# A change to a kernel

A Trainium2 kernel in Tile for eight cores. Each change is traced through the code before it is run; then its result is given, and at the end why.

## The inputs

From the reference program:

~~~python
D_MODEL = 1024
BATCH = 1
SEQ = 512
DEPTH = 1
N_META = 16
CHUNK = 64
PAD = CHUNK - N_META
M_HEADS = 4
R_HEADS = 4
HEAD_DIM = D_MODEL // (M_HEADS + R_HEADS)
M_WIDTH = M_HEADS * HEAD_DIM
R_WIDTH = R_HEADS * HEAD_DIM
MIX_WIDTH = M_WIDTH + R_WIDTH
PROJ_WIDTH = 4 * M_WIDTH + 4 * R_WIDTH + 2 * M_HEADS
PEER_HEADS = 8
PEER_KEYS = 128
PEER_EXPERTS = PEER_KEYS * PEER_KEYS
PEER_TOPK = 16
PEER_QDIM = 256
PEER_TOKEN_BLOCK = 256
ROPE_BASE = 10000.0
EPS = 1e-6
kernel_name = "hymba_mlstm_retnet_peer_block"
F32 = jnp.float32
_drawn_inputs = setup_float32
def setup_float32(seed: int = 0) -> dict:
    key = jax.random.key(0)
    ks = jax.random.split(key, 16)
    nrm = jax.random.normal
    x = nrm(ks[0], (BATCH, SEQ, D_MODEL), F32)
    meta_tokens = nrm(ks[1], (N_META, D_MODEL), F32)
    norm1_w = 1.0 + 0.01 * nrm(ks[2], (DEPTH, D_MODEL), F32)
    w_in = nrm(ks[3], (DEPTH, D_MODEL, PROJ_WIDTH), F32) * D_MODEL ** -0.5
    i_bias = 0.1 * nrm(ks[4], (DEPTH, M_HEADS), F32)
    f_bias = jnp.linspace(3.0, 6.0, M_HEADS, dtype=F32)[None, :] + 0.01 * nrm(ks[5], (DEPTH, M_HEADS), F32)
    gate_bias = jnp.concatenate([i_bias, f_bias], axis=-1)
    m_norm_w = 1.0 + 0.01 * nrm(ks[6], (DEPTH, M_WIDTH), F32)
    r_norm_w = 1.0 + 0.01 * nrm(ks[7], (DEPTH, R_WIDTH), F32)
    w_out = nrm(ks[8], (DEPTH, MIX_WIDTH, D_MODEL), F32) * MIX_WIDTH ** -0.5
    norm2_w = 1.0 + 0.01 * nrm(ks[9], (DEPTH, D_MODEL), F32)
    peer_w_query = nrm(ks[10], (DEPTH, D_MODEL, PEER_HEADS * PEER_QDIM), F32) * D_MODEL ** -0.5
    peer_sub_keys = nrm(ks[11], (DEPTH, 2, PEER_KEYS, PEER_QDIM // 2), F32) * (PEER_QDIM // 2) ** -0.5
    peer_w_down = nrm(ks[12], (DEPTH, PEER_EXPERTS, D_MODEL), F32) * D_MODEL ** -0.5
    peer_w_up = nrm(ks[13], (DEPTH, PEER_EXPERTS, D_MODEL), F32) * PEER_HEADS ** -0.5
    final_norm_w = 1.0 + 0.01 * nrm(ks[14], (D_MODEL,), F32)
    return {"x": x, "meta_tokens": meta_tokens, "norm1_w": norm1_w, "w_in": w_in,
            "gate_bias": gate_bias, "m_norm_w": m_norm_w, "r_norm_w": r_norm_w, "w_out": w_out,
            "norm2_w": norm2_w, "peer_w_query": peer_w_query, "peer_sub_keys": peer_sub_keys,
            "peer_w_down": peer_w_down, "peer_w_up": peer_w_up, "final_norm_w": final_norm_w}
def setup_float32(seed=0):
    import zlib
    import numpy as np
    out = dict(_drawn_inputs(seed))
    spreads = {}
    factors = {'m_norm_w': 23.843, 'r_norm_w': 41.726, 'norm2_w': 21.29, 'final_norm_w': 33.123}
    for name, (base, spread) in spreads.items():
        noise = np.random.default_rng([zlib.crc32(name.encode()), seed]).standard_normal(out[name].shape)
        drawn = base * np.exp(spread * noise) if base else spread * noise
        out[name] = __import__('jax').numpy.asarray(drawn.astype(out[name].dtype))
    for name, factor in factors.items():
        out[name] = (out[name] * factor).astype(out[name].dtype)
    return out
def setup_inputs():
    return {k: jnp.asarray(v).astype(jnp.bfloat16) for k, v in setup_float32(0).items()}
~~~

## The kernel

This version passes the check below. Parts that the changes do not touch are left out, as marked.

~~~python
import contextlib
import numpy as np
from concourse import mybir
import concourse.bass as bass
F32 = mybir.dt.float32
BF = mybir.dt.bfloat16
FH = mybir.dt.float16
U32 = mybir.dt.uint32
I32 = mybir.dt.int32
ALU = mybir.AluOpType
AF = mybir.ActivationFunctionType
AX = mybir.AxisListType
# ... lines 13 to 21 left out
def bc(ap, axis, n):
    shape = list(ap.shape)
    shape[axis] = n
    return ap.broadcast_to(shape)
def _cand_segments():
    segs, off = [], 0
    for k1 in range(8):
        n = 16 // (k1 + 1)
        segs.append((off, k1, n))
        off += n
    return segs, off, off + 8
def _tables():
# ... lines 34 to 38 left out
    rope = np.zeros((2, 128, 2, 528), np.float16)
    rope[0, :, 0] = 1.0
    rope[1, :, 0] = cs
    rope[1, :, 1] = sn
    core = np.zeros((8, 128, 16), np.float32)
# ... lines 44 to 52 left out
    code = np.zeros(ncand, np.int32)
    for off, k1, n in segs:
        code[off:off + n] = k1 * 16 + np.arange(n)
    code[o8:o8 + 8] = (np.arange(8) + 8) * 16
    return rope, core, np.ascontiguousarray(np.broadcast_to(code[None, :], (128, ncand)))
def kernel(tc, ins, outs):
    nc = tc.nc
    out = outs[0]
    V, S, G, T = nc.vector, nc.scalar, nc.gpsimd, nc.tensor
    segs, o8, NC = _cand_segments()
    rope_np, core_np, code_np = _tables()
    d_rope = nc.inline_tensor(rope_np, name="rope_tab")
    d_core = nc.inline_tensor(core_np, name="core_tab")
    d_code = nc.inline_tensor(code_np, name="code_tab")
    pid = nc.sync.partition_id()
    m4 = pid & 4
    mix = m4 >> 2
    hd = pid & 3
# ... lines 71 to 80 stand in the diff
    def after(inst, other):
# ... lines 82 to 87 stand in the diff
        cst["cc"] = cst["cm"].__enter__()
        cst["n"] = 0
    def closed():
        cst["cm"].__exit__(None, None, None)
    def a2a(dst, src, pat, form):
        cc = cst["cc"]
        r = cc.sems[cst["n"]]
        cst["n"] += 1
        inc = cc.remote_dma_broadcast_einops(dst, src, remote_sem=r, **{form: pat})
        cc.wait_inc(r, inc, acquire=[dst])
    wdT = P0.tile([128, 8, 2048], BF, name="wdT")
    wu = P0.tile([128, 16, 1024], BF, name="wu")
    xall = [P0.tile([128, 8, 8, 32], FH, name="xall%d" % i) for i in range(2)]
    ysend = [P0.tile([128, 8, 32], FH, name="ysend%d" % i) for i in range(2)]
    yrecv = [P0.tile([128, 8, 32], FH, name="yrecv%d" % i) for i in range(2)]
    act = P0.tile([128, 2, 16, 256], BF, name="act")
    q16 = P0.tile([128, 2, 2, 256], FH, name="q16")
    wq = P0.tile([128, 8, 256], BF, name="wq")
    keysT = P0.tile([128, 1, 256], BF, name="keysT")
    coreT = P0.tile([128, 16], F32, name="coreT")
    ident32 = P0.tile([128, 128], F32, name="ident32")
    tri32 = P0.tile([128, 128], F32, name="tri32")
    ones32 = P0.tile([128, 128], F32, name="ones32")
    nmask = P0.tile([128, 128], F32, name="nmask")
    ident16 = P0.tile([128, 128], FH, name="ident16")
    perm16 = P0.tile([128, 128], FH, name="perm16")
    identb = P0.tile([128, 128], BF, name="identb")
    iok = P0.tile([128, 16, 16], FH, name="iok")
    ion = P0.tile([128, 128], I32, name="ion")
    code = P0.tile([128, NC], I32, name="code")
    h2 = [P0.tile([128, 8, 32], F32, name="h2_%d" % i) for i in range(2)]
    wrow = P0.tile([24, 128], BF, name="wrow")
    wvf = P0.tile([128, 3, 8], F32, name="wvf")
    onesb = P0.tile([128, 128], BF, name="onesb")
    isM = coreT[:, 0:1]
    isR = coreT[:, 1:2]
    V.memset(onesb[:], 1.0)
    epst = P0.tile([128, 1], F32, name="epst")
    V.memset(epst[:], EPS)
    V.memset(ones32[:], 1.0)
    G.affine_select(ident32[:], ones32[:], [[-1, 128]], ALU.is_equal, 0.0, base=0, channel_multiplier=1)
    G.affine_select(tri32[:], ones32[:], [[1, 128]], ALU.is_ge, 0.0, base=0, channel_multiplier=-1)
    G.tensor_scalar(nmask[:], tri32[:], -1.0e4, 1.0e4, ALU.mult, ALU.add)
    G.tensor_copy(ident16[:], ident32[:])
    G.tensor_copy(identb[:], ident32[:])
    G.tensor_copy(perm16[:, 0:64], ident32[:, 64:128])
    G.tensor_copy(perm16[:, 64:128], ident32[:, 0:64])
    warm = P0.tile([128, 512], BF, name="warm")
    V.memset(warm[:], 0.0)
    wbk = wps.tile([128, 512], F32, name="wbk")
    def heat(n, w=None, m=None):
        w = warm[:, 0:128] if w is None else w
        m = warm[:] if m is None else m
        for _ in range(n):
            hm = T.matmul(wbk[:, 0:m.shape[-1]], w, m, start=True, stop=True)
        return hm
    heat(24)
    P1 = tc.alloc_tile_pool(name="mixer", bufs=1)
    wo = P1.tile([128, 8, 1024], BF, name="wo")
    xmine = P1.tile([32, 2, 1024], BF, name="xmine")
    xT = P1.tile([128, 8, 528], BF, name="xT")
    w1 = P1.tile([128, 8], BF, name="w1")
    wg = P1.tile([128, 8, 8], BF, name="wg")
    wsrc = ins["w_in"][0].rearrange("(k p) c -> p k c", p=128)
    wbase = m4 * 512 + hd * 128
    nc.sync.dma_start_transpose(out=xT[:, :, 0:16], in_=ins["meta_tokens"][:, :])
    nc.sync.dma_start_transpose(out=xT[:, :, 16:528], in_=ins["x"][0])
    gb = P1.tile([128, 8], BF, name="gb")
    nc.scalar.dma_start(out=w1[:], in_=ins["norm1_w"][0].rearrange("(k p) -> p k", p=128))
    nc.scalar.dma_start(out=gb[:], in_=bc(ins["gate_bias"][0:1, :], 0, 128))
    nc.scalar.dma_start(out=wg[:], in_=wsrc[:, :, 4096:4104])
    wosrc = ins["w_out"][0].rearrange("(h p) d -> p h d", p=128)
    nc.scalar.dma_start(out=wo[:, :, 0:256], in_=wosrc[:, :, 0:256])
    S.preload_act_table_set("natural_log_exp_and_others")
    win = P1.tile([128, 8, 514], BF, name="win")
    rope = P1.tile([128, 2, 528], FH, name="rope")
    def load_win(q):
        nc.sync.dma_start(out=win[:, :, 128 * q:128 * q + 128], in_=wsrc[:, :, bass.ds(wbase + 512 * q, 128)])
    nc.sync.dma_start(out=coreT[:], in_=d_core[bass.ds(pid, 1), :, :].rearrange("o p f -> p (o f)"))
    load_win(0)
    load_win(1)
    nc.sync.dma_start(out=rope[:], in_=d_rope[bass.ds(mix, 1), :, :, :].rearrange("o p a f -> p (o a) f"))
    load_win(2)
    load_win(3)
    nw2 = P1.tile([128, 2, 128], BF, name="nw2")
# ... lines 173 to 190 stand in the diff
    for k in range(8):
        if k in (2, 6):
            G.tensor_tensor(sq[:, k, :], xT[:, k, :], xT[:, k, :], ALU.mult)
        else:
            S.activation(sq[:, k, :], xT[:, k, :], AF.Square)
        xo = V.tensor_scalar(xw[:, k, :], xT[:, k, :], wvf[:, 0, k:k + 1], None, ALU.mult)
    g4 = P1.tile([128, 8, 2, 4], F32, name="g4")
    g4o = V.tensor_tensor(g4[:], wg[:].rearrange("p k (a h) -> p k a h", a=2),
                    bc(bc(coreT[:, 8:12].unsqueeze(1).unsqueeze(1), 1, 8), 2, 2), ALU.mult)
    with nc.allow_low_precision(reason="selection of one bf16 weight"):
        V.tensor_reduce(win[:, :, 512:514], g4[:], AX.X, ALU.add)
    after(g4o, xo)
    gbs = P1.tile([128, 2, 4], F32, name="gbs")
    V.tensor_tensor(gbs[:], gb[:].rearrange("p (a h) -> p a h", a=2),
                    bc(coreT[:, 8:12].unsqueeze(1), 1, 2), ALU.mult)
    gbias = P1.tile([128, 2], F32, name="gbias")
    V.tensor_reduce(gbias[:], gbs[:], AX.X, ALU.add)
    for k in (0, 2):
        hmm = heat(3, m=xw[:, k, 0:512])
    G.iota(iok[:], [[1, 16], [0, 16]], base=0, channel_multiplier=0, allow_small_or_imprecise_dtypes=True)
    G.iota(ion[:], [[1, 128]], base=0, channel_multiplier=0)
    def tk(c):
        return (0, 16) if c == 0 else (16 + 128 * (c - 1), 128)
    ssb = bank([128, 18])
    ssum = P1.tile([128, 5], F32, name="ssum")
    V.memset(ssum[:], 1024.0)
    for c in range(5):
        o, n = tk(c)
        for k in range(8):
            smm = T.matmul(ssb[:n, c:c + 1], sq[:, k, o:o + n], onesb[:, 0:1], start=k == 0, stop=k == 7)
            if k == 0:
                after(smm, hmm)
# ... lines 223 to 225 left out
        return P1.tile([128, w], F32, name=name)
    lrs, rstd = sm("lrs"), sm("rstd")
    S.activation(lrs[:], ssum[:], AF.Ln, scale=1.0 / 1024, bias=epst[:])
    S.activation(rstd[:], lrs[:], AF.Exp, scale=-0.5)
    qT = P1.tile([128, 512], FH, name="qT")
    kT = P1.tile([128, 528], FH, name="kT")
    qr = P1.tile([128, 512], FH, name="qr")
    kr = P1.tile([128, 528], FH, name="kr")
    qb = bank([128, 512])
    for k in range(8):
        qmm = T.matmul(qb[:], win[:, k, 0:128], xw[:, k, 16:528], start=k == 0, stop=k == 7)
        if k == 0:
            after(qmm, smm)
    graw = P1.tile([128, 5, 2], F32, name="graw")
    V.memset(graw[:], 0.0)
    for c in range(5):
        o, n = tk(c)
        for k in range(8):
            gmm = T.matmul(ssb[:n, 8 + 2 * c:10 + 2 * c], xw[:, k, o:o + n], win[:, k, 512:514], start=k == 0, stop=k == 7)
            if k == 0:
                after(gmm, qmm)
    V.tensor_copy(graw[:, 1:5, :], ssb[:, 10:18].rearrange("p (c a) -> p c a", a=2))
    V.tensor_copy(graw[:16, 0, :], ssb[:16, 8:10])
    kmb = bank([128, 16])
    for k in range(8):
        kmm = T.matmul(kmb[:], win[:, k, 128:256], xw[:, k, 0:16], start=k == 0, stop=k == 7)
        if k == 0:
            after(kmm, gmm)
    kb = bank([128, 512])
    for k in range(8):
        T.matmul(kb[:], win[:, k, 128:256], xw[:, k, 16:528], start=k == 0, stop=k == 7)
    zeros = P1.tile([128, 128], F32, name="zeros")
    G.memset(zeros[:], 0.0)
    gi, ff, e1, lf, lfm = sm("gi"), sm("ff"), sm("e1"), sm("lf"), sm("lfm")
    pre, FF, u = sm("pre"), sm("FF"), sm("u")
    V.tensor_tensor(ff[:], graw[:, :, 1], rstd[:], ALU.mult)
    V.tensor_scalar(ff[:], ff[:], gbias[:, 1:2], None, ALU.add)
    V.tensor_single_scalar(e1[:], ff[:], -80.0, ALU.max)
    S.activation(e1[:], e1[:], AF.Exp, scale=-1.0)
    e1ln = S.activation(e1[:], e1[:], AF.Ln, bias=1.0)
    V.tensor_tensor(gi[:], graw[:, :, 0], rstd[:], ALU.mult)
    V.tensor_scalar(gi[:], gi[:], gbias[:, 0:1], isM, ALU.add, ALU.mult)
    V.scalar_tensor_tensor(lf[:], e1[:], -1.0, ff[:], ALU.mult, ALU.min)
    V.scalar_tensor_tensor(lf[:], lf[:], isM, coreT[:, 2:7], ALU.mult, ALU.add)
    V.memset(lfm[:], 0.0)
    V.tensor_copy(lfm[:16, 0:1], lf[:16, 0:1])
    V.tensor_copy(lfm[:, 1:5], lf[:, 1:5])
    V.tensor_tensor_scan(pre[:], lfm[:], zeros[:, 0:5], 0.0, ALU.add, ALU.add)
    V.tensor_tensor(pre[:], pre[:], lfm[:], ALU.subtract)
    fb = bank([128, 8])
    T.matmul(fb[:, 0:5], tri32[:], lfm[:], start=True, stop=False)
    fmm = T.matmul(fb[:, 0:5], ones32[:], pre[:], start=False, stop=True)
    uu = V.tensor_tensor(u[:], gi[:], fb[:, 0:5], ALU.subtract)
    dg = P1.tile([128, 5, 128], F32, name="dg")
    Mb = P1.tile([128, 512], F32, name="Mb")
# ... lines 281 to 288 stand in the diff
            if c == 0:
                T.matmul(ubm[:], ones32[:16, :], dg[:16, 0, 0:16], start=True, stop=True)
                V.tensor_reduce(m0[:], ubm[:], AX.X, ALU.max)
                V.tensor_single_scalar(m0[:], m0[:], 0.0, ALU.max)
# ... lines 293 to 318 stand in the diff
                          reason="gate chain first")
    kmc = V.tensor_copy(kr[:, 0:16], kmb[:])
    after(kmc, uu)
    rotate(qT, qr, 0, 256, 16)
    rotate(kT, kr, 0, 16, 0)
    rotate(kT, kr, 16, 272, 0)
    vt = P1.tile([128, 5, 129], FH, name="vt")
    on = P1.tile([128, 4, 128], F32, name="on")
    th = P1.tile([128, 4, 128], F32, name="th")
# ... lines 328 to 342 stand in the diff
    post = P1.tile([128, 4, 128], F32, name="post")
    V.tensor_scalar(nwr[:], nw2[:, 1, :], isR, None, ALU.mult)
    V.tensor_scalar(nwb[:], nw2[:, 0, :], isM, None, ALU.mult)
    onw = P1.tile([128, 4, 128], F32, name="onw")
    mcol, emr = sm("mcol", 4), sm("emr", 4)
# ... lines 348 to 373 stand in the diff
    hh = P1.tile([128, 4, 128], F32, name="hh")
    den, dneg = sm("den", 4), sm("dneg", 4)
    bst = P1.tile([128, 4, 6], F32, name="bst")
    mv = P1.tile([128, 4, 2], F32, name="mv")
# ... lines 378 to 515 stand in the diff
            for k in range(8):
                mm(b[:], wq[:, k, 128 * p:128 * p + 128], xall[hf][:, :, k, :], start=k == 0, stop=k == 7)
            S.copy(q16[:, hf, p, :].rearrange("p (g r t) -> p r g t", g=2, r=8), b[:].rearrange("p r (g t) -> p r g t", g=2))
        fence()
    def down(hf, *es_):
        for e in es_:
            b = bank([128, 2, 256], tag="dn")
            for i in range(2):
                for k in range(8):
                    mm(b[:, i, :].rearrange("p (r f) -> p r f", r=8), wdT[:, k, 128 * (e + i):128 * (e + i) + 128],
                             xall[hf][:, :, k, :], start=k == 0, stop=k == 7)
# ... lines 527 to 541 stand in the diff
                mm(b[:, i, p, :], q16[:, hf, p, 128 * i:128 * i + 128], keysT[:, 0, 128 * p:128 * p + 128], start=True, stop=True)
        op = V.scalar_tensor_tensor(scp[:].rearrange("p t a n -> p (t a) n"),
                               b[:].rearrange("p t a n -> p (t a) n").bitcast(I32), -128,
# ... lines 545 to 550 stand in the diff
        scr = [rp.tile([128, 128], F32, name="scr%d" % i) for i in range(4)]
        for t in range(2):
            for p in range(2):
                vm_ = V.max(s16[:, t, p, 0:8], scf[:, t, p, :])
                if gate is not None and t + p == 2:
                    after(vm_, gate)
        for t in range(2):
            for p in range(2):
                V.match_replace(scr[2 * t + p][:], s16[:, t, p, 0:8], scf[:, t, p, :], -3.0e38)
        for t in range(2):
            for p in range(2):
                V.max(s16[:, t, p, 8:16], scr[2 * t + p][:])
        ii = rp.tile([128, 2, 2, 16], I32, name="ii")
        ih = rp.tile([128, 2, 2, 16], FH, name="ih")
        cand = rp.tile([128, 2, NC], F32, name="cand")
        for off, k1, n in segs:
            V.tensor_tensor(cand[:, :, off:off + n], bc(s16[:, :, 0, k1:k1 + 1], 2, n), s16[:, :, 1, 0:n], ALU.add)
        V.tensor_tensor(cand[:, :, o8:o8 + 8], s16[:, :, 0, 8:16], bc(s16[:, :, 1, 0:1], 2, 8), ALU.add)
        V.tensor_single_scalar(ii[:], s16[:].bitcast(I32), 127, ALU.bitwise_and)
        V.tensor_copy(ih[:], ii[:])
        ci = cand[:].bitcast(I32)
        V.scalar_tensor_tensor(ci, ci, -256, bc(code[:].unsqueeze(1), 1, 2), ALU.bitwise_and, ALU.bitwise_or)
        top = rp.tile([128, 2, 16], F32, name="top")
        scr2 = [rp.tile([128, NC], F32, name="scrb%d" % i) for i in range(2)]
# ... lines 575 to 580 left out
        kk = rp.tile([128, 2, 2, 16], I32, name="kk")
        kf = rp.tile([128, 2, 2, 16], FH, name="kf")
        ti = top[:].bitcast(I32)
# ... lines 584 to 586 left out
        ex = rp.tile([128, 2, 16], F32, name="ex")
        zz = rp.tile([128, 2], F32, name="zz")
        V.tensor_tensor(ex[:], top[:], bc(top[:, :, 0:1], 2, 16), ALU.subtract)
        xe = S.activation(ex[:], ex[:], AF.Exp)
        for o in behind:
            after(xe, o)
        trip = rp.tile([128, 3, 2, 16], FH, name="trip")
        eq = rp.tile([128, 2, 2, 16, 16], FH, name="eq")
        for a in range(2):
            V.tensor_tensor(eq[:, a], bc(kf[:, a].unsqueeze(2), 2, 16), bc(iok[:].unsqueeze(1), 1, 2), ALU.is_equal)
        for a in range(2):
            V.tensor_tensor(eq[:, a], eq[:, a], bc(ih[:, :, a, :].unsqueeze(3), 3, 16), ALU.mult)
        with nc.allow_low_precision(reason="sum of one nonzero small integer"):
            for a in range(2):
                V.tensor_reduce(trip[:, a], eq[:, a].rearrange("p t k s -> p t s k"), AX.X, ALU.add)
        V.tensor_reduce(zz[:], ex[:], AX.X, ALU.add)
        V.reciprocal(zz[:], zz[:])
        V.tensor_tensor(trip[:, 2], ex[:], bc(zz[:].unsqueeze(2), 2, 16), ALU.mult)
        return trip
    def rout_send(trip, hold=False):
        rsend = rp.tile([16, 8, 3, 32], FH, name="rsend")
        rrecv = rrecvs[0 if hold else 1]
        for a in range(3):
            b = bank([16, 2, 8, 16], FH)
            for t in range(2):
                tp(b[:, t].rearrange("p r f -> p (r f)"), trip[:, a, t, :], ident16[:])
            rs_ = S.copy(rsend[:, :, a, :].rearrange("p r (t f) -> p r t f", t=2), b[:].rearrange("p t r f -> p r t f"))
        fence()
        if hold:
            G.tensor_copy(rrecv[:, 0, 0:2], wdT[:, 0, 1024:2048:512])
            opened(4, rrecvs[0][:], rrecvs[1][:], grecv[:])
        a2a(rrecv[:], rsend[:], "R p S a f -> S (R p) a f", "rearrange")
        return rrecv, rs_
    def onehot(rrecv, g, gate=None):
        A = ohp.tile([128, 128, 16], FH, name="A")
        B = ohp.tile([128, 128, 16], FH, name="B")
        ts = slice(16 * g, 16 * g + 16)
        op = V.tensor_tensor(A[:], iot[:], bc(rrecv[:, 0, ts].unsqueeze(1), 1, 128), ALU.is_equal)
        V.tensor_tensor(B[:], iot[:], bc(rrecv[:, 1, ts].unsqueeze(1), 1, 128), ALU.is_equal)
        V.tensor_tensor(B[:], B[:], bc(rrecv[:, 2, ts].unsqueeze(1), 1, 128), ALU.mult)
        if gate is not None:
            after(op, gate)
        return A, B
    def gate_tile(hf, g, AB):
        gs2 = gsend[:, hf].rearrange("p s i t -> p (s i) t")
        A, B = AB
        for q in range(4):
            b = bank([128, 4, 128])
            for i in range(4):
                mm(b[:, i, :], B[:, :, 4 * q + i], A[:, :, 4 * q + i], start=True, stop=True)
            last = S.copy(gs2[:, :, 16 * g + 4 * q:16 * g + 4 * q + 4], b[:].rearrange("p t i -> p i t"))
        fence()
        return last
    def gate_send(hf):
        a2a(grecv[:, hf], gsend[:, hf], "R p S i f -> S p R i f", "rearrange")
    wusrc = ins["peer_w_up"][0].rearrange("(e p) d -> p e d", p=128)
    def load_wu(lo, hi, src):
        g = V.tensor_copy(wu[:, lo:hi, 0:1].rearrange("p a b -> p (a b)"), src)
        for i in range(lo, hi, 2):
            nc.sync.dma_start(out=wu[:, i:i + 2, :], in_=wusrc[:, i:i + 2, :])
        return g
# ... lines 648 to 663 stand in the diff
    g4_ = down(1, 2, 4)
# ... lines 665 to 671 stand in the diff
    gate_tile(0, 0, oh)
    oh = onehot(r0, 1)
# ... lines 674 to 680 stand in the diff
    oh = onehot(r1, 1)
    glu = down(1, 12, 14)
    glast = gate_tile(1, 1, oh)
    gate_send(1)
    closed()
    acc = P2.tile([128, 2, 8, 32], F32, name="acc")
    s2f = P2.tile([128, 2, 8, 32], BF, name="s2f")
    hwf = P2.tile([128, 2, 8, 32], F32, name="hwf")
    for hf in range(2):
        for e in range(16):
            a4 = act[:, hf, e].rearrange("p (r f) -> p r f", r=8)
            V.tensor_tensor(a4, a4, grecv[:, hf, :, e, :], ALU.mult)
    def up(hf, ds, tag="bk"):
        b = bank([128, len(ds), 256], tag=tag)
        fence()
        for i, d in enumerate(ds):
            for e in range(16):
                mm(b[:, i, :], wu[:, e, 128 * d:128 * d + 128], act[:, hf, e, :], start=e == 0, stop=e == 15)
        return b
    rcvs = {}
    for hf, d0, n in ((0, 0, 8), (1, 0, 4), (1, 4, 3), (1, 7, 1)):
        rcvs[hf, d0] = P2.tile([128, 8, n, 32], BF, name="rcv%d%d" % (hf, d0))
    def send(hf, d0, n, banks, behind=None):
        snd = P2.tile([128, 8, n, 32], BF, name="snd%d%d" % (hf, d0))
        rcv = rcvs[hf, d0]
        o = 0
        for b in banks:
            m = b.shape[1]
            cp = S.copy(snd[:, :, o:o + m, :], b[:].rearrange("p d (s f) -> p s d f", s=8))
            if behind is not None:
                after(cp, behind.pop(0))
                behind = behind or None
            o += m
        a2a(rcv[:], snd[:], "R p S d f -> S p R d f", "rearrange")
        return rcv
    def absorb(hf, d0, n, rcv):
        hs = slice(d0, d0 + n)
        V.tensor_reduce(acc[:, hf, hs], rcv[:].rearrange("p r d f -> p d f r"), AX.X, ALU.add)
        V.tensor_tensor(h2[hf][:, hs], h2[hf][:, hs], acc[:, hf, hs], ALU.add)
        sq_ = S.activation(s2f[:, hf, hs], h2[hf][:, hs], AF.Square)
        V.tensor_tensor(hwf[:, hf, hs], h2[hf][:, hs], bc(wvf[:, 2, hs].unsqueeze(2), 2, 32), ALU.mult)
        return sq_
    orecvs = [b[0:32].rearrange("p h s i t -> p (h s i t)").rearrange("p (r d) -> p r d", r=8) for b in (gsend, grecv)]
    def final(hf):
        osend = P2.tile([32, 1024], BF, name="osend%d" % hf)
# ... lines 726 to 768 left out
~~~

## The check

Each version is built for the chip and then run in the instruction-level simulator with its race detector on. The run must end, and the outputs must be finite and agree with the reference within bounds. A version can fail by a data race, a semaphore race, a deadlock, NaN or inf, wrong values, a read of memory that it has not written, or a refusal by the build. The simulator fills memory that was never written with NaN and refuses most reads of bytes that still belong to an earlier tile. Tile gives a tile its slot at its first write; tiles of one tag take their slots in the order in which the code first writes them, while other ready work may be reordered; a deadlock over slots is found when the kernel is built.

## Change 1, to the kernel above

~~~diff
--- before.py
+++ after.py
@@ -71,10 +71,15 @@
     es = contextlib.ExitStack()
     P0 = es.enter_context(tc.sbuf_pool(name="keep", bufs=1))
     wps = es.enter_context(tc.psum_pool(name="wps", bufs=1))
-    pst = contextlib.ExitStack()
-    ps = pst.enter_context(tc.psum_pool(name="ps", bufs=7))
-    pools = {"bk": ps}
-    def bank(shape, dt=F32, tag="bk"):
+    pools = {"bk": es.enter_context(tc.psum_pool(name="ps2", bufs=4)),
+             "dn": es.enter_context(tc.psum_pool(name="ps3", bufs=3))}
+    rot = {"n": 0}
+    def bank(shape, dt=F32, tag=None):
+        if tag is None:
+            tag = "bk"
+            if rot["n"] is not None:
+                tag = "bk" if rot["n"] % 7 < 4 else "dn"
+                rot["n"] += 1
         return pools[tag].tile(shape, dt, name=tag, tag=tag)
     def bcast(dst, src, rows=128):
         nc.sync.dma_start(out=dst, in_=src)
@@ -82,6 +87,22 @@
         tc.add_manual_dep(inst.ins, other.ins.name,
                           mybir.DependencyInfo(mybir.DependencyClass.NoSync, mybir.DependencyReason.DATA),
                           reason="issue order")
+    def seq(*insts):
+        for a, b in zip(insts, insts[1:]):
+            after(b, a)
+    st = {"cur": None, "prev": None}
+    def note(inst):
+        if st["prev"] is not None:
+            after(inst, st["prev"])
+            st["prev"] = None
+        st["cur"] = inst
+        return inst
+    def mm(*a, **k):
+        return note(T.matmul(*a, **k))
+    def tp(*a, **k):
+        return note(T.transpose(*a, **k))
+    def fence():
+        st["prev"] = st["cur"]
     cst = {}
     def opened(n, *bufs):
         cst["cm"] = tc.collective(replica_groups=RG, shared_outs=list(bufs), sems=n)
@@ -173,18 +194,17 @@
     nc.sync.dma_start(out=nw2[:, 0, :], in_=bc(ins["m_norm_w"][0:1, bass.ds(hd * 128, 128)], 0, 128))
     nc.sync.dma_start(out=nw2[:, 1, :], in_=bc(ins["r_norm_w"][0:1, bass.ds(hd * 128, 128)], 0, 128))
     for i in range(2):
+        nc.sync.dma_start(out=xmine[:, i, :], in_=ins["x"][0, bass.ds(pid * 32 + 256 * i, 32), :])
+    nc.sync.dma_start(out=wrow[8:16, :], in_=ins["norm2_w"][0].rearrange("(k p) -> k p", p=128))
+    nc.sync.dma_start(out=wrow[16:24, :], in_=ins["final_norm_w"].rearrange("(k p) -> k p", p=128))
+    nc.sync.dma_start(out=wrow[0:8, :], in_=ins["norm1_w"][0].rearrange("(k p) -> k p", p=128))
+    for i in range(2):
         nc.sync.dma_start_transpose(out=wdT[:, :, 512 * i:512 * i + 512],
                                     in_=ins["peer_w_down"][0, 512 * i:512 * i + 512, :])
     nc.sync.dma_start_transpose(out=keysT[:], in_=ins["peer_sub_keys"][0].rearrange("a n q -> (a n) q"))
     for i in range(1, 4):
         nc.sync.dma_start(out=wo[:, :, 256 * i:256 * i + 256], in_=wosrc[:, :, 256 * i:256 * i + 256])
-    for i in range(2):
-        nc.sync.dma_start(out=xmine[:, i, :], in_=ins["x"][0, bass.ds(pid * 32 + 256 * i, 32), :])
-    nc.sync.dma_start(out=wrow[8:16, :], in_=ins["norm2_w"][0].rearrange("(k p) -> k p", p=128))
-    nc.sync.dma_start(out=wrow[16:24, :], in_=ins["final_norm_w"].rearrange("(k p) -> k p", p=128))
-    nc.sync.dma_start(out=wrow[0:8, :], in_=ins["norm1_w"][0].rearrange("(k p) -> k p", p=128))
     nc.sync.dma_start(out=code[:], in_=d_code[:, :])
-    nc.sync.dma_start(out=wq[:], in_=ins["peer_w_query"][0].rearrange("(k p) c -> p k c", p=128))
     V.tensor_copy(wvf[:, 0, :], w1[:])
     xw = P1.tile([128, 8, 528], FH, name="xw")
     sq = P1.tile([128, 8, 528], BF, name="sq")
@@ -281,8 +301,9 @@
     m0 = sm("m0", 1)
     ubm = bank([128, 16])
     ub, lnr = sm("ub"), sm("lnr")
-    def running(c0, c1, behind=None):
+    def running(c0, c1):
         ubc = bank([128, 256])
+        sc_ = []
         for c in range(c0, c1):
             n = tk(c)[1]
             V.tensor_scalar(dg[:n, c, :n], ident32[:n, :n], u[:n, c:c + 1], None, ALU.mult)
@@ -293,26 +314,23 @@
             else:
                 lo = 128 * (c - 1)
                 bl = lo % 256
-                um = T.matmul(ubc[:, bl:bl + 128], ones32[:], dg[:, c, :], start=True, stop=True)
-                if behind is not None:
-                    after(um, behind)
-                V.tensor_tensor_scan(Mb[:, lo:lo + 128], ubc[:, bl:bl + 128], zeros[:],
-                                     m0[:, 0:1] if c == 1 else Mb[:, lo - 1:lo], ALU.max, ALU.max)
+                mm(ubc[:, bl:bl + 128], ones32[:], dg[:, c, :], start=True, stop=True)
+                sc_.append(V.tensor_tensor_scan(Mb[:, lo:lo + 128], ubc[:, bl:bl + 128], zeros[:],
+                                                m0[:, 0:1] if c == 1 else Mb[:, lo - 1:lo], ALU.max, ALU.max))
+        return sc_
     running(0, 3)
     V.tensor_copy(FF[:], fb[:, 0:5])
     V.tensor_scalar(lnr[:], lrs[:], -0.5, float(-0.5 * np.log(128.0)), ALU.mult, ALU.add)
     V.tensor_tensor(ub[:], u[:], lnr[:], ALU.add)
-    def rotate(dst, raw, lo, hi, off, behind=None):
+    def rotate(dst, raw, lo, hi, off):
         n = hi - lo
         b = bank([128, n])
-        rm = T.matmul(b[:], perm16[:], raw[:, lo:hi], start=True, stop=True)
-        if behind is not None:
-            after(rm, behind)
+        mm(b[:], perm16[:], raw[:, lo:hi], start=True, stop=True)
         t1 = P1.tile([128, n], FH, name="rt1_%d_%d" % (off, n))
         t2 = P1.tile([128, n], FH, name="rt2_%d_%d" % (off, n))
-        V.tensor_tensor(t2[:], b[:], rope[:, 1, off + lo:off + hi], ALU.mult)
+        v1 = V.tensor_tensor(t2[:], b[:], rope[:, 1, off + lo:off + hi], ALU.mult)
         (G if n > 16 else V).tensor_tensor(t1[:], raw[:, lo:hi], rope[:, 0, off + lo:off + hi], ALU.mult)
-        V.tensor_tensor(dst[:, lo:hi], t1[:], t2[:], ALU.add)
+        return v1, V.tensor_tensor(dst[:, lo:hi], t1[:], t2[:], ALU.add)
     for cp in (S.copy(qr[:], qb[:]), S.copy(kr[:, 16:528], kb[:])):
         tc.add_manual_dep(cp.ins, e1ln.ins.name,
                           mybir.DependencyInfo(mybir.DependencyClass.NoSync, mybir.DependencyReason.DATA),
@@ -328,15 +346,16 @@
     for c in range(5):
         G.tensor_copy(vt[:tk(c)[1], c, 128:129], isM[:tk(c)[1]])
     def values(c0, c1):
+        ons = []
         for c in range(c0, c1):
             o, n = tk(c)
             b = bank([128, 256])
             for k in range(8):
-                vm = T.matmul(b[:n, :], xw[:, k, o:o + n], win[:, k, 256:512], start=k == 0, stop=k == 7)
+                mm(b[:n, :], xw[:, k, o:o + n], win[:, k, 256:512], start=k == 0, stop=k == 7)
             S.activation(vt[:n, c, 0:128], b[:n, 0:128], AF.Copy, scale=rstd[:n, c:c + 1])
             if c > 0:
-                V.tensor_scalar(on[:, c - 1, :], b[:, 128:256], rstd[:, c:c + 1], -80.0, ALU.mult, ALU.max)
-        return vm
+                ons.append(V.tensor_scalar(on[:, c - 1, :], b[:, 128:256], rstd[:, c:c + 1], -80.0, ALU.mult, ALU.max))
+        return ons
     nwb = P1.tile([128, 128], F32, name="nwb")
     nwr = P1.tile([128, 128], F32, name="nwr")
     sg = P1.tile([128, 4, 128], F32, name="sg")
@@ -348,26 +367,29 @@
     V.scalar_tensor_tensor(mcol[:], lrs[:, 1:5], -0.5, FF[:, 1:5], ALU.mult, ALU.add)
     def sides(half):
         hs = slice(2 * half, 2 * half + 2)
-        S.activation(th[:, hs], on[:, hs], AF.Exp, scale=-1.0)
+        first = S.activation(th[:, hs], on[:, hs], AF.Exp, scale=-1.0)
         S.activation(th[:, hs], th[:, hs], AF.Ln, bias=1.0)
         S.activation(th[:, hs], th[:, hs], AF.Exp, scale=-1.0)
+        return first
     def mcols(half):
         hs = slice(2 * half, 2 * half + 2)
         mcb = bank([128, 2])
         for c in range(2):
             lo = 256 * half + 128 * c
-            T.matmul(mcb[:, c:c + 1], Mb[0:1, lo:lo + 128], ones32[0:1, 0:1], start=True, stop=True)
-        V.tensor_tensor(mcol[:, hs], mcol[:, hs], mcb[:], ALU.add)
+            mm(mcb[:, c:c + 1], Mb[0:1, lo:lo + 128], ones32[0:1, 0:1], start=True, stop=True)
+        mo = V.tensor_tensor(mcol[:, hs], mcol[:, hs], mcb[:], ALU.add)
         S.activation(emr[:, hs], mcol[:, hs], AF.Exp, scale=-1.0)
+        return mo
     def sides2(half):
         hs = slice(2 * half, 2 * half + 2)
         if half:
-            S.activation(sg[:, hs], th[:, hs], AF.Identity, scale=isM, bias=isR)
+            so = S.activation(sg[:, hs], th[:, hs], AF.Identity, scale=isM, bias=isR)
         else:
-            V.tensor_scalar(sg[:, hs], th[:, hs], isM, isR, ALU.mult, ALU.add)
+            so = V.tensor_scalar(sg[:, hs], th[:, hs], isM, isR, ALU.mult, ALU.add)
         G.tensor_tensor(onw[:, hs], on[:, hs], bc(nwr[:].unsqueeze(1), 1, 2), ALU.mult)
         G.tensor_tensor(post[:, hs], th[:, hs], onw[:, hs], ALU.mult)
         G.tensor_tensor(post[:, hs], post[:, hs], bc(nwb[:].unsqueeze(1), 1, 2), ALU.add)
+        return so
     Dm = P1.tile([128, 5, 512], FH, name="Dm")
     dd = P1.tile([128, 4, 128], F32, name="dd")
     Pm = P1.tile([128, 5, 512], FH, name="Pm")
@@ -378,138 +400,156 @@
     rh = sm("rh", 4)
     yy = P1.tile([128, 4, 128], FH, name="yy")
     def attend(half):
+        dds, pms = [], []
         for c in range(2 * half + 3):
             o, n = tk(c)
             lo, hi = max(128 * max(c - 1, 0), 256 * half), 256 * half + 256
             dl = 128 * (c - 1)
             if c > 0 and dl >= 256 * half:
-                V.scalar_tensor_tensor(dd[:, c - 1, :], Mb[:, dl:dl + 128], u[:, c:c + 1], nmask[:], ALU.subtract, ALU.max)
+                dds.append(V.scalar_tensor_tensor(dd[:, c - 1, :], Mb[:, dl:dl + 128], u[:, c:c + 1], nmask[:], ALU.subtract, ALU.max))
                 S.activation(Dm[:, c, dl:dl + 128], dd[:, c - 1, :], AF.Exp, scale=-1.0, bias=lnr[:, c:c + 1])
                 if dl + 128 < hi:
                     S.activation(Dm[:, c, dl + 128:hi], Mb[:, dl + 128:hi], AF.Exp, scale=-1.0, bias=ub[:, c:c + 1])
             else:
                 S.activation(Dm[:n, c, lo:hi], Mb[:n, lo:hi], AF.Exp, scale=-1.0, bias=ub[:n, c:c + 1])
-            b = bank([128, 256])
-            smm_ = T.matmul(b[:n, 0:hi - lo], kT[:, o:o + n], qT[:, lo:hi], start=True, stop=True)
-            V.tensor_tensor(Pm[:n, c, lo:hi], b[:n, 0:hi - lo], Dm[:n, c, lo:hi], ALU.mult)
-        return smm_
-    def outs(half):
-        b = bank([128, 2, 129])
+            if c % 2 == 0:
+                b2 = bank([128, 2, 256])
+            b = b2[:, c % 2, :]
+            mm(b[:n, 0:hi - lo], kT[:, o:o + n], qT[:, lo:hi], start=True, stop=True)
+            pms.append(V.tensor_tensor(Pm[:n, c, lo:hi], b[:n, 0:hi - lo], Dm[:n, c, lo:hi], ALU.mult))
+        return dds, pms
+    def outs(half, i, b):
+        c = 2 * half + i
+        for jj in range(c + 2):
+            n = tk(jj)[1]
+            mm(b[:, i, :], Pm[:n, jj, 128 * c:128 * c + 128], vt[:n, jj, :], start=jj == 0, stop=jj == c + 1)
+    def finish_a(half, b):
+        hs = slice(2 * half, 2 * half + 2)
+        o = [V.scalar_tensor_tensor(dneg[:, hs], b[:, :, 128], -1.0, emr[:, hs], ALU.mult, ALU.max)]
+        o.append(V.tensor_tensor(den[:, hs], b[:, :, 128], dneg[:, hs], ALU.max))
+        o.append(V.reciprocal(den[:, hs], den[:, hs]))
+        return o
+    def finish_b(half, b):
+        hs = slice(2 * half, 2 * half + 2)
+        o = []
         for i in range(2):
             c = 2 * half + i
-            for jj in range(c + 2):
-                n = tk(jj)[1]
-                om = T.matmul(b[:, i, :], Pm[:n, jj, 128 * c:128 * c + 128], vt[:n, jj, :], start=jj == 0, stop=jj == c + 1)
-        return b, om
-    def finish(half, b):
-        hs = slice(2 * half, 2 * half + 2)
-        V.scalar_tensor_tensor(dneg[:, hs], b[:, :, 128], -1.0, emr[:, hs], ALU.mult, ALU.max)
-        V.tensor_tensor(den[:, hs], b[:, :, 128], dneg[:, hs], ALU.max)
-        V.reciprocal(den[:, hs], den[:, hs])
+            o.append(V.scalar_tensor_tensor(hh[:, c, :], b[:, i, 0:128], den[:, c:c + 1], sg[:, c, :], ALU.mult, ALU.mult))
         for i in range(2):
             c = 2 * half + i
-            V.scalar_tensor_tensor(hh[:, c, :], b[:, i, 0:128], den[:, c:c + 1], sg[:, c, :], ALU.mult, ALU.mult)
-            V.bn_stats(bst[:, c, :], hh[:, c, :])
-            V.bn_aggr(mv[:, c, :], bst[:, c, :])
-        S.activation(rh[:, hs], mv[:, hs, 1], AF.Ln, bias=epst[:])
+            o.append(V.bn_stats(bst[:, c, :], hh[:, c, :]))
+        for i in range(2):
+            c = 2 * half + i
+            o.append(V.bn_aggr(mv[:, c, :], bst[:, c, :]))
+        ln_ = S.activation(rh[:, hs], mv[:, hs, 1], AF.Ln, bias=epst[:])
         S.activation(rh[:, hs], rh[:, hs], AF.Exp, scale=-0.5)
         for i in range(2):
             c = 2 * half + i
-            V.scalar_tensor_tensor(hh[:, c, :], hh[:, c, :], mv[:, c, 0:1], post[:, c, :], ALU.subtract, ALU.mult)
-            S.activation(yy[:, c, :], hh[:, c, :], AF.Copy, scale=rh[:, c:c + 1])
+            o.append(V.scalar_tensor_tensor(hh[:, c, :], hh[:, c, :], mv[:, c, 0:1], post[:, c, :], ALU.subtract, ALU.mult))
+            yo = S.activation(yy[:, c, :], hh[:, c, :], AF.Copy, scale=rh[:, c:c + 1])
+        return o, ln_, yo
     def deliver(half, behind):
-        hs = slice(2 * half, 2 * half + 2)
         yb = bank([128, 256], FH)
         for i in range(2):
             c = 2 * half + i
-            ty = T.transpose(yb[:, 128 * i:128 * i + 128], yy[:, c, :], ident16[:])
-            if i == 0:
-                after(ty, behind)
-        V.tensor_copy(ysend[half][:].rearrange("p s f -> p (s f)"), yb[:])
+            tp(yb[:, 128 * i:128 * i + 128], yy[:, c, :], ident16[:])
+        fence()
+        yc = V.tensor_copy(ysend[half][:].rearrange("p s f -> p (s f)"), yb[:])
+        after(yc, behind)
         if half == 0:
             G.tensor_copy(yrecv[0][:, 0, 0:2], wdT[:, 0, 0:1024:512])
             G.tensor_copy(yrecv[0][:, 1, 0:2], keysT[:, 0, 0:2])
             opened(4, yrecv[0][:], yrecv[1][:], xall[0][:], xall[1][:])
         a2a(yrecv[half][:], ysend[half][:], "R p S f -> S p R f", "rearrange")
-    values(0, 3)
-    mcols(0)
-    attend(0)
-    sides(0)
-    sides2(0)
-    vmm = values(3, 5)
-    b0, _ = outs(0)
-    finish(0, b0)
-    rotate(qT, qr, 256, 512, 16, vmm)
-    rotate(kT, kr, 272, 528, 0, vmm)
-    running(3, 5, vmm)
-    mcols(1)
-    s1_ = attend(1)
-    sides(1)
-    sides2(1)
+        return yc
     xres = P1.tile([128, 2, 8, 32], F32, name="xres")
     for hf in range(2):
         b = bank([128, 8, 32], BF)
         for d in range(8):
-            T.transpose(b[:, d, :], xmine[:, hf, 128 * d:128 * d + 128], identb[0:32, 0:32])
+            tp(b[:, d, :], xmine[:, hf, 128 * d:128 * d + 128], identb[0:32, 0:32])
         S.copy(xres[:, hf], b[:])
     wvb2 = bank([128, 24], BF)
-    T.transpose(wvb2[:], wrow[:, :], identb[0:24, 0:24])
+    tp(wvb2[:], wrow[:, :], identb[0:24, 0:24])
     V.tensor_copy(wvf[:, 1:3, :], wvb2[:, 8:24].rearrange("p (a k) -> p a k", a=2))
-    deliver(0, s1_)
-    b1, o1_ = outs(1)
-    finish(1, b1)
-    def project(hf, behind=None):
-        hb = [bank([128, 4, 32]) for _ in range(2)]
-        s2 = P0.tile([128, 8, 32], BF, name="s2_%d" % hf)
-        hw = P0.tile([128, 8, 32], F32, name="hw_%d" % hf)
-        r2 = P0.tile([128, 32], F32, name="r2_%d" % hf)
-        xn = P0.tile([128, 8, 32], FH, name="xn_%d" % hf)
-        sb = bank([128, 32])
+    on0 = values(0, 3)
+    mo0 = mcols(0)
+    after(mo0, on0[-1])
+    _, pm0 = attend(0)
+    sides(0)
+    sg0 = sides2(0)
+    fence()
+    rq = rotate(qT, qr, 256, 512, 16)
+    rk = rotate(kT, kr, 272, 528, 0)
+    sc1 = running(3, 5)
+    fence()
+    on1 = values(3, 4)
+    fence()
+    b0 = bank([128, 2, 129])
+    for i in range(2):
+        outs(0, i, b0)
+    fence()
+    fa = finish_a(0, b0)
+    fb_, _, yo0 = finish_b(0, b0)
+    seq(pm0[-1], *rq, *rk, sg0, *fa, *fb_)
+    on1 += values(4, 5)
+    fence()
+    seq(fb_[-1], *on1, *sc1)
+    yc0 = deliver(0, sc1[-1])
+    wqg = V.tensor_copy(wq[:, 0, 0:2], ysend[0][:, 0, 0:2])
+    nc.sync.dma_start(out=wq[:], in_=ins["peer_w_query"][0].rearrange("(k p) c -> p k c", p=128))
+    dd1, pm1 = attend(1)
+    fence()
+    mo1 = mcols(1)
+    fence()
+    seq(yc0, wqg, *dd1, mo1, *pm1)
+    after(sides(1), yo0)
+    sides2(1)
+    s2, hw, r2, xn, hbs = {}, {}, {}, {}, {}
+    def project(hf):
+        hb = hbs[hf] = bank([128, 9, 32])
+        s2[hf] = P0.tile([128, 8, 32], BF, name="s2_%d" % hf)
+        hw[hf] = P0.tile([128, 8, 32], F32, name="hw_%d" % hf)
+        o = []
         for j in range(2):
             js = slice(4 * j, 4 * j + 4)
             for d in range(4):
                 dd = 4 * j + d
                 for h in range(8):
-                    pm = T.matmul(hb[j][:, d, :], wo[:, h, 128 * dd:128 * dd + 128], yrecv[hf][:, h, :], start=h == 0, stop=h == 7)
-                    if behind is not None:
-                        after(pm, behind)
-                        behind = None
-            V.tensor_tensor(h2[hf][:, js], hb[j][:], xres[:, hf, js, :], ALU.add)
-            S.activation(s2[:, js], h2[hf][:, js], AF.Square)
-            V.tensor_tensor(hw[:, js], h2[hf][:, js], bc(wvf[:, 1, js].unsqueeze(2), 2, 32), ALU.mult)
+                    mm(hb[:, dd, :], wo[:, h, 128 * dd:128 * dd + 128], yrecv[hf][:, h, :], start=h == 0, stop=h == 7)
+            o.append(V.tensor_tensor(h2[hf][:, js], hb[:, js], xres[:, hf, js, :], ALU.add))
+            S.activation(s2[hf][:, js], h2[hf][:, js], AF.Square)
+            o.append(V.tensor_tensor(hw[hf][:, js], h2[hf][:, js], bc(wvf[:, 1, js].unsqueeze(2), 2, 32), ALU.mult))
+        fence()
+        return o
+    def project_norm(hf):
+        r2[hf] = P0.tile([128, 32], F32, name="r2_%d" % hf)
+        sb = hbs[hf][:, 8, :]
         for k in range(8):
-            T.matmul(sb[:], onesb[:], s2[:, k, :], start=k == 0, stop=k == 7)
-        heat(5, m=s2[:].rearrange("p k f -> p (k f)"))
-        S.activation(r2[:], sb[:], AF.Ln, scale=1.0 / 1024, bias=epst[:])
-        S.activation(r2[:], r2[:], AF.Exp, scale=-0.5)
-        V.tensor_tensor(xn[:], hw[:], bc(r2[:].unsqueeze(1), 1, 8), ALU.mult)
-        return pm, xn
-    def spread(hf, xn):
-        a2a(xall[hf][:], xn[:], "R p k f -> S p R k f", "repeat")
-    pm, xn0 = project(0, o1_)
-    deliver(1, pm)
-    spread(0, xn0)
-    _, xn1 = project(1)
-    spread(1, xn1)
-    closed()
-    P1.release()
-    pst.close()
-    pools["bk"] = es.enter_context(tc.psum_pool(name="ps2", bufs=4))
-    pools["dn"] = es.enter_context(tc.psum_pool(name="ps3", bufs=3))
-    P2 = tc.alloc_tile_pool(name="peer", bufs=1, reuse_waits="tile")
-    st = {"cur": None, "prev": None}
-    def note(inst):
-        if st["prev"] is not None:
-            after(inst, st["prev"])
-            st["prev"] = None
-        st["cur"] = inst
-        return inst
-    def mm(*a, **k):
-        return note(T.matmul(*a, **k))
-    def tp(*a, **k):
-        return note(T.transpose(*a, **k))
-    def fence():
-        st["prev"] = st["cur"]
+            mm(sb, onesb[:], s2[hf][:, k, :], start=k == 0, stop=k == 7)
+        fence()
+        S.activation(r2[hf][:], sb, AF.Ln, scale=1.0 / 1024, bias=epst[:])
+        return S.activation(r2[hf][:], r2[hf][:], AF.Exp, scale=-0.5)
+    def spread(hf):
+        xn[hf] = P0.tile([128, 8, 32], FH, name="xn_%d" % hf)
+        xo_ = V.tensor_tensor(xn[hf][:], hw[hf][:], bc(r2[hf][:].unsqueeze(1), 1, 8), ALU.mult)
+        a2a(xall[hf][:], xn[hf][:], "R p k f -> S p R k f", "repeat")
+        return xo_
+    pj0 = project(0)
+    seq(pm1[-1], *pj0)
+    b1 = bank([128, 2, 129])
+    outs(1, 0, b1)
+    fence()
+    ex0 = project_norm(0)
+    outs(1, 1, b1)
+    fence()
+    fa = finish_a(1, b1)
+    xn0 = spread(0)
+    fb_, ln1, _ = finish_b(1, b1)
+    seq(pj0[-1], *fa, xn0, *fb_)
+    after(ln1, ex0)
+    note(heat(6))
+    fence()
+    deliver(1, fb_[-1])
     def query(hf):
         for p in range(2):
             b = bank([128, 8, 32])
@@ -527,15 +567,8 @@
             fence()
             glu = S.activation(act[:, hf, e:e + 2, :], b[:], AF.Gelu)
         return glu
-    iot = P2.tile([128, 128, 16], FH, name="iot")
-    G.iota(iot[:], [[1, 128], [0, 16]], base=0, channel_multiplier=0, allow_small_or_imprecise_dtypes=True)
-    gsend = P2.tile([128, 2, 8, 16, 32], BF, name="gsend")
-    grecv = P2.tile([128, 2, 8, 16, 32], BF, name="grecv")
-    rp = tc.alloc_tile_pool(name="route", bufs=2, reuse_waits="tile")
-    ohp = tc.alloc_tile_pool(name="onehot", bufs=2, reuse_waits="tile")
-    rrecvs = [P2.tile([128, 3, 32], FH, name="rrecv%d" % i) for i in range(2)]
     def scores(hf):
-        scp = rp.tile([128, 2, 2, 128], I32, name="scp")
+        scp = P0.tile([128, 2, 2, 128], I32, name="scp%d" % hf)
         b = bank([128, 2, 2, 128])
         for i in range(2):
             for p in range(2):
@@ -545,6 +578,24 @@
                                bc(ion[:].unsqueeze(1), 1, 4), ALU.bitwise_and, ALU.bitwise_or)
         fence()
         return scp, op
+    rot["n"] = None
+    query(0)
+    down(0, 0)
+    scp0, op0 = scores(0)
+    down(0, 2)
+    project(1)
+    project_norm(1)
+    spread(1)
+    closed()
+    P1.release()
+    P2 = tc.alloc_tile_pool(name="peer", bufs=1, reuse_waits="tile")
+    iot = P2.tile([128, 128, 16], FH, name="iot")
+    G.iota(iot[:], [[1, 128], [0, 16]], base=0, channel_multiplier=0, allow_small_or_imprecise_dtypes=True)
+    gsend = P2.tile([128, 2, 8, 16, 32], BF, name="gsend")
+    grecv = P2.tile([128, 2, 8, 16, 32], BF, name="grecv")
+    rp = tc.alloc_tile_pool(name="route", bufs=2, reuse_waits="tile")
+    ohp = tc.alloc_tile_pool(name="onehot", bufs=2, reuse_waits="tile")
+    rrecvs = [P2.tile([128, 3, 32], FH, name="rrecv%d" % i) for i in range(2)]
     def route(hf, scp, behind=(), gate=None):
         scf = scp[:].bitcast(F32)
         s16 = rp.tile([128, 2, 2, 16], F32, name="s16")
@@ -648,16 +699,10 @@
     for i in range(2, 4):
         nc.sync.dma_start_transpose(out=wdT[:, :, 512 * i:512 * i + 512],
                                     in_=ins["peer_w_down"][0, 512 * i:512 * i + 512, :])
-    query(0)
-    down(0, 0)
-    scp0, op0 = scores(0)
-    gate = load_wu(0, 4, xall[1][:, 0, 0, 0:4])
-    after(gate, op0)
-    down(0, 2)
+    down(0, 4)
     query(1)
-    down(0, 4)
     scp1, _ = scores(1)
-    t0 = route(0, scp0, gate=gate)
+    t0 = route(0, scp0)
     down(0, 6)
     down(1, 0)
     r0, rs0 = rout_send(t0, True)
@@ -665,7 +710,7 @@
     t1 = route(1, scp1, (rs0, g4_))
     down(1, 6)
     down(0, 8, 10)
-    gate = load_wu(4, 10, r0[:, 0, 0:6])
+    gate = load_wu(0, 6, r0[:, 0, 0:6])
     r1, _ = rout_send(t1)
     oh = onehot(r0, 0, gate)
     down(0, 12)
@@ -674,7 +719,7 @@
     down(0, 14)
     gate_tile(0, 1, oh)
     gate_send(0)
-    gate = load_wu(10, 16, r1[:, 0, 0:6])
+    gate = load_wu(6, 16, r1[:, 0, 0:10])
     oh = onehot(r1, 0, gate)
     down(1, 8, 10)
     gate_tile(1, 0, oh)
~~~

### Trace

1. Hunks in order.
 - PSUM: pool `ps` (7 banks) becomes `ps2` (4, tag `bk`) plus `ps3` (3, tag `dn`) from the start, and `bank` rotates the tags by `rot["n"] % 7`.
 - `seq` is new; `note`, `mm`, `tp` and `fence` move up.
 - DMA order: `xmine` and `wrow` load earlier, and `wq` moves behind a gate `wqg`.
 - Mixer helpers return instructions. `attend` packs two score blocks into `b2 [128,2,256]`, and `outs`/`finish` are split.
 - `project` uses one bank `hb [128,9,32]` whose row 8 holds the norm sum.
 - `spread(0)` precedes `deliver(1)`.
 - `query(0)`, `down(0,0)`, `scores(0)` and `down(0,2)` run inside the first collective.
 - `scp` moves from `rp` to `P0`.
 - `load_wu` ranges become 0..6 and 6..16.

2. PSUM space and shapes. `wps` 1 + 4 + 3 = 8 banks, all of PSUM. `b2` is 2*256*4 = 2048 B, exactly one bank. `hb` is 9*32*4 = 1152 B. `b1` is 2*129*4 = 1032 B. No tile spans two banks.

3. Do shared banks lose partial sums? The Trainium skill's PSUM page says `first_mm` clears written bits over the bank, not data. In `b2` each block is a single `start=True, stop=True` matmul. In `hb`, row 8 starts only after every row has finished its `h` loop, since `project`'s `fence()` holds the first norm matmul behind the last projection. `b1` runs group i=0 to its stop, then i=1, with the norm group in another bank. No open group is cleared.

4. Tag numbering. 0 to 3 `ssb,qb,kmb,kb` (bk); 4 to 6 `fb,ubm,ubc` (dn); 7 to 9 rotates (bk); 10 `xres` (bk); 11 `xres`, 12 `wvb2`, 13 values c=0 (dn); 14, 15 values, 16 mcols, 17 attend (bk); 18 attend, 19, 20 rotates (dn); 21 `ubc`, 22 values 3, 23 `b0`, 24 values 4 (bk); 25 `yb`, 26, 27 attend(1) (dn); 28 attend, 29 mcols, 30 `hb`, 31 `b1` (bk); 32 `yb` (dn).

5. Can `seq(fb_[-1], *on1, *sc1)` starve a slot? `ubc` 21 is held until `sc1`, which follows both `on1`. `v22` is held until `on1[0]`, which follows `fb_`, and `b0` 23 until `fb_`. Then 24 needs the fourth bk slot, last used by 17. That is freed by `pm0[0]` and `pm0[1]`, which no `seq` holds back. Exactly four are held and all four fit; `fb_` then frees 23 and the chain drains.

6. Same question for `seq(yc0, wqg, *dd1, mo1, *pm1)`. The fence puts the last attend(1) score before `mcols(1)`, and no `pm1` may release a bank before `mo1`. Held: 26 and 27 in dn, with 25 freed by `yc0`; 28 and 29 in bk, where 21 to 24 are finished. Three dn and four bk slots suffice.

7. Some edges point from a later-traced instruction to an earlier one, such as `sg0` after `rk` and `sc1` after `on1`. Do they close a cycle? `rk` needs `raw`, `rope` and PE, not `sg`. `on1` needs `xw`, `win` and `rstd`, not Mb columns 256 and up. `fa` and `fb_` of half 0 read `sg`, `emr` and `b0`, none from `sc1`. `pm1` is not an input of `mo1`. Each `after` joins two instructions of one engine. The graph stays acyclic.

8. The second half: `seq(pj0[-1], *fa, xn0, *fb_)`, with `after(ln1, ex0)`. `fa` needs both `outs(1, …)`; the second follows `project_norm(0)` by fence. `ex0` needs only that norm sum. Nothing there waits for `fa`.

9. Collective count: `opened(4, …)`; sends are `deliver(0)` sems[0], `spread(0)` sems[1], `deliver(1)` sems[2], `spread(1)` sems[3]. Each has its own semaphore and the order is the same on every core. `query(0)` reads `xall[0]` after `wait_inc(r, inc, acquire=[dst])`.

10. Transposes beside remote writes: the SP transposes of `wdT` 0..1023 and `keysT` are read by two `G.tensor_copy` into `yrecv[0]` before `opened`. Those of 1024..2047 stand after `closed()`. The hang cause in the Trainium skill's debugging page is kept out at the printed places.

11. Moved reads. `down(0,0)` and `down(0,2)` read `wdT` columns 0..511, loaded by i=0. `wq` is gated by `wqg` and its DMA precedes `query(0)`. The `load_wu` sources have 6 and 10 columns, equal to their ranges, and cover 0..15. hf=0 blocks 0,2 / 4 / 6 / 8,10 / 12 / 14 are complete. `P1.release()` follows `project(1)`, the last reader of `wo` and `xres`.

12. SBUF space. P0: 65536 (`wdT`,`wu`) + 8192 + 2048 + 16384 + 2048 + 4096 + 512 = 98816; small constants and `h2`, `wrow`, `wvf`, `warm` bring 106604; `s2,hw,r2,xn` 4352 give 110956; `scp0,scp1` 4096 give 115052. P1: through `sq` 56832; through the small columns 57472; through `Mb` 66792; rotate scratch 68904; through `onw` 81458; `Dm,dd,Pm,hh` 95794; `bst,mv,yy,xres` 98994.

13. The sum is 214046 B against about 208 KiB (about 212,800 B) if `scp1` counts while P1 lives; without it 211998 B fits. `scp1` is first created by `scores(1)`, after `P1.release()`; `scp0` overlaps P1. Whether the pool reserves `scp1` early is not settled by any printed line, and the Trainium skill gives the usable size only as about 208 KiB. This stays the main risk, of type H. The later phase keeps its sum, since `rp` loses what P0 gains.

14. Weighing: order, slots, semaphores and values close. The riskiest new access is the norm sum in `hb[:, 8, :]`, closed by `fence()` at the end of `project`. The one open danger is a build refusal for space. The forecast is a pass, with refusal as the alternative.

Verdict before the run: it passes the check (chance of passing: 60 in 100).

### Result

The version was refused by the build.

~~~text
ValueError: Not enough space for pool "mixer" with 97.03125 kb per partition, max_allocated=0 in MemoryType.SB. There was 95.4375 kb per partition left
Pool allocated at kernel.py:200
~~~

## Trying a fix

Step 13 found this fault: pool "mixer" is `P1`. It asks for 97.03125 kb (99360 B) and 95.4375 kb (97728 B) is left, 1632 B short, because `P0` reserves `scp1`, 2048 B, throughout. Taking `scp1` from `P2`, which follows `P1.release()`, frees it.

~~~diff
--- before.py
+++ after.py
@@ -569,5 +569,5 @@
         return glu
     def scores(hf):
-        scp = P0.tile([128, 2, 2, 128], I32, name="scp%d" % hf)
+        scp = (P2 if hf else P0).tile([128, 2, 2, 128], I32, name="scp%d" % hf)
         b = bank([128, 2, 2, 128])
         for i in range(2):
~~~

With `scp1` out of `P0`, 99776 B is left for 99360 B, a margin of 416 B. `scores(0)` never evaluates `P2`, and `scores(1)` runs after it is bound. The later phase keeps the total of the passing kernel: 2048 B more in `P0`, 2048 B more in `P2`, 4096 B less in `rp`. Slot order and semaphores were hidden by the refusal and remain the risk; the trace of them closes, so a pass is likelier. Chance of passing: 76 in 100.

The patched version deadlocked.

~~~text
concourse.bass_interp.DeadlockException: Deadlock detected!
Core 0, ins I-570, InstTensorScalarPtr from kernel.py::318 deadlocked waiting for instruction I-616, InstTensorScalarPtr from kernel.py::357 to start in instruction I-570
Core 0, ins I-572, InstMatmult from kernel.py::101 deadlocked waiting for instruction I-570, InstTensorScalarPtr from kernel.py::318 to complete in instruction I-572
Core 0, ins I-573, InstTensorScalarPtr from kernel.py::318 deadlocked waiting for instruction I-572, InstMatmult from kernel.py::101 to complete in instruction I-573
Core 0, ins I-573, InstTensorScalarPtr from kernel.py::318 deadlocked waiting for instruction I-570, InstTensorScalarPtr from kernel.py::318 to complete in instruction I-573
Core 0, ins I-575, InstMatmult from kernel.py::101 deadlocked waiting for instruction I-572, InstMatmult from kernel.py::101 to start in instruction I-575
[cut]
~~~

### A second try, on top of the first

The space fault is gone; a deadlock that it hid shows. The code matches I-570 and I-573 to the two scans of `running(3, 5)`, I-572 to its second `mm`, I-616 to the last of `on1`. Both halves of `ubc` share one bank, so I-572 waits for the first scan. `seq(fb_[-1], *on1, *sc1)` holds that scan behind I-616, whose matmuls, like those of `outs(0)`, stand behind I-572 by `fence()`. The message is cut after I-575. The first scan must precede `fa`, `fb_` and `on1`. In `seq(yc0, wqg, *dd1, mo1, *pm1)`, packed in `b2`, the scores of `c` 1 and 3 wait for `pm1[0]` and `pm1[2]`, which stand behind `mo1`; but by `fence()` `mo1` follows only the last score, of `c` 4, which is alone in its `b2`, so no cycle is shown there. The patch moves `mo1` behind `pm1[2]` as a precaution.

~~~diff
--- before.py
+++ after.py
@@ -491,8 +491,8 @@
     fa = finish_a(0, b0)
     fb_, _, yo0 = finish_b(0, b0)
-    seq(pm0[-1], *rq, *rk, sg0, *fa, *fb_)
+    seq(pm0[-1], *rq, *rk, sc1[0], sg0, *fa, *fb_)
     on1 += values(4, 5)
     fence()
-    seq(fb_[-1], *on1, *sc1)
+    seq(fb_[-1], *on1, *sc1[1:])
     yc0 = deliver(0, sc1[-1])
     wqg = V.tensor_copy(wq[:, 0, 0:2], ysend[0][:, 0, 0:2])
@@ -502,5 +502,5 @@
     mo1 = mcols(1)
     fence()
-    seq(yc0, wqg, *dd1, mo1, *pm1)
+    seq(yc0, wqg, *dd1, *pm1[:3], mo1, *pm1[3:])
     after(sides(1), yo0)
     sides2(1)
~~~

The first scan needs its `dg`, its matmul, `zeros` and earlier `Mb`, and stands behind `pm0[-1]`, `rq` and `rk`, none of which waits for I-572, so I-572 and all fenced behind it can run. Three scores' products precede `mo1`; the last two need the matmuls of `c` 3 and 4, and no product behind `mo1` holds those. Slots still suffice: `ubc` stays held until the second scan, and banks 26 to 29 fit. `hb` has its reads in matmul order. Semaphores and the later phase remain unrun, which is the risk left; a pass is likelier. Chance of passing: 79 in 100.

The patched version passed the check.

The run confirms that `mixer` fits with `scp1` in `P2`, and that the new order ends, without a race and within bounds; it was not run on a chip. The patch cures the fault for the check. It gives up `scp1` in `P0`, the first scan behind `on1`, and `mo1` ahead of every `pm1`. The edit for `mo1` was not tested alone. The first try's "the trace of them closes" was false.

## Why change 1 failed

Space: a pool's bytes include tiles first made after a later pool is released. This is read from the first message. The 97728 B left imply about 115,100 B charged, near step 12's 115052 B with both `scp` tiles and about 2,100 B above 113004 B with `scp0` alone. Before the change `scp` lived in `rp`, allocated after `P1.release()`.

Order: Tile serializes two engines' accesses to one bank of one PSUM tile, even at disjoint columns; the Trainium skill's PSUM page gives the reason, a bank collision. A read of one half therefore precedes the matmul traced after it into the other half. A `seq` edge must not hold that read behind work fenced after that matmul.

Before the change no `seq` ordered Vector instructions. The scans of `ubc` could run as their matmuls finished, and each score block had a bank of its own, so no read stood between two score matmuls of one bank.

On a chip. The build refuses this version, so no program exists and nothing reaches a chip.

The trace in hindsight. For the refusal, step 13 went wrong. Step 12 had the total: 115052 + 98994 = 214046 B, which is about 1,200 B above about 212,800 B. Step 13 then excused it: "Whether the pool reserves `scp1` early is not settled by any printed line", and the forecast of step 14 went with the smaller sum. The code spoke against that: `P0` is entered first, has no printed release before `P1`, and `scp%d` gives two names under `bufs=1`, so the tiles share no slot.

The byte sums were slightly low. The 99360 B for `mixer` exceed step 12's 98994 B by 366 B, which is what rounding each printed tile up to a multiple of 32 B adds.

Steps 5 to 7 missed the deadlock that the run reported, at `sc1`. Steps 5 and 6 counted slots but not the accesses inside one bank. Step 7 listed what `on1` reads, and left out that its matmuls queue behind a fence and that a packed bank makes a matmul wait for the preceding read. Its "The graph stays acyclic" was false, and so was step 14's statement that the order closes. The patched version's pass supports the slot counts of steps 5 and 6, not their order.

To carry over. When a tile moves into a pool that is still open when another pool is allocated, charge every name it will ever have there, including tiles first made after a neighbouring pool is released, and compare the padded sum with the space left when that neighbour is allocated. When order edges are added, trace them together with the queue fences and with the waits between reads and writes of one PSUM bank; a count of slots does not show such a cycle.
